# A change to a kernel

A Trainium2 kernel in raw Bass. Each change is traced through the code before it is run; then its result is given, and at the end why.

## The inputs

From the reference program:

~~~python
D_MODEL = 1024
BATCH = 1
SEQ = 512
DEPTH = 1
DEC_BATCH = 1
DEC_SEQ = 32
PAST_LEN = 512
CHUNK = 64
N_HEADS = 16
Q_LORA = 256
KV_LORA = 128
NOPE_DIM = 64
ROPE_DIM = 32
V_DIM = 64
QK_DIM = NOPE_DIM + ROPE_DIM
ROPE_THETA = 10000.0
Q_BLOCK = 128
LRU_WIDTH = D_MODEL
LRU_BLOCKS = 8
LRU_BLOCK_W = LRU_WIDTH // LRU_BLOCKS
LRU_CONV_W = 4
RG_C = 8.0
D_FF = 2816
FFN_CONV_W = 3
EPS = 1e-6
N_IN = Q_LORA + KV_LORA + ROPE_DIM + LRU_WIDTH + 2 * D_MODEL
IN_SPLITS = (Q_LORA,
             Q_LORA + KV_LORA,
             Q_LORA + KV_LORA + ROPE_DIM,
             Q_LORA + KV_LORA + ROPE_DIM + LRU_WIDTH,
             Q_LORA + KV_LORA + ROPE_DIM + LRU_WIDTH + D_MODEL)
kernel_name = 'hybrid_mla_rglru_convffn_stream_step'
~~~

The reference program's inputs, by name, type and shape:

~~~text
x_prompt: float32 [1, 512, 1024]
x_sample: float32 [1, 32, 1024]
cache_kv_latent: float32 [1, 1, 512, 128]
cache_k_rope: float32 [1, 1, 512, 32]
state_lru_h: float32 [1, 1, 1024]
state_lru_conv: float32 [1, 1, 3, 1024]
state_ffn_conv: float32 [1, 1, 2, 5632]
g_mix_norm: float32 [1, 1024]
w_in: float32 [1, 1024, 3488]
g_q_a: float32 [1, 256]
w_q_b: float32 [1, 256, 1536]
g_kv_a: float32 [1, 128]
w_kv_b: float32 [1, 128, 2048]
g_qn: float32 [1, 64]
g_qr: float32 [1, 32]
g_kn: float32 [1, 64]
g_kr: float32 [1, 32]
lru_conv_w: float32 [1, 4, 1024]
lru_conv_b: float32 [1, 1024]
w_rg: float32 [1, 8, 128, 128]
b_rg: float32 [1, 1024]
w_ig: float32 [1, 8, 128, 128]
b_ig: float32 [1, 1024]
lru_lambda: float32 [1, 1024]
w_out: float32 [1, 1024, 1024]
g_ffn_norm: float32 [1, 1024]
w_up: float32 [1, 1024, 5632]
ffn_conv_w: float32 [1, 3, 5632]
ffn_conv_b: float32 [1, 5632]
w_down: float32 [1, 2816, 1024]
~~~

## The kernel

This version passes the check below. Parts that the changes do not touch are left out, as marked.

~~~python
import numpy as np
import concourse.bass as bass
from concourse import mybir
from concourse.alu_op_type import AluOpType as ALU
F32 = mybir.dt.float32
F32R = mybir.dt.float32r
I32 = mybir.dt.int32
ACT = mybir.ActivationFunctionType
X = mybir.AxisListType.X
P = 128
D = 1024
KD = D // P
SEQ, DEC, PAST = 512, 32, 512
CHUNK = 64
NH, NOPE, ROPE, VD = 16, 64, 32, 64
QK = NOPE + ROPE
HR = ROPE // 2
QL, KVL = 256, 128
# ... lines 19 to 27 left out
S0 = SEQ + PAD
T = S0 + DEC
HT = T // 2
LEAD = 4
NK = SEQ + PAST + DEC
NKT = NK // P + 1
LASTP = P - DEC
NT = SEQ // P
TOK = [(i * P, 0, P) for i in range(NT)] + [(S0, LASTP, DEC)]
NTT = len(TOK)
# ... lines 38 to 44 left out
COLUMNS = {"U": LAT, "A": LAT + D, "B": LAT + 2 * D}
I_LAT, I_IN = 0, 4
I_G = I_IN + NF
I_OUT = I_G + 12
# ... lines 49 to 54 left out
NP_ = NH // 2
# ... lines 56 to 64 left out
        self.sem, self.n, self.term = sem, 0, 0
    def on(self, instruction, by=1):
# ... lines 67 to 85 left out
def layer(nc, i, c, o):
    from contextlib import ExitStack
    ctx = ExitStack()
    with ctx:
        base = 16512
        def at(name, shape, offset, dtype=F32):
# ... lines 92 to 100 left out
        ident = fixed("ident", [P, P])
        ones = fixed("ones", [P, P])
        rope = fixed("rope", [P, NTT, 2, ROPE])
        bc = fixed("bc", [P, KVL + QK + ROPE])
# ... lines 105 to 116 left out
        U = fixed("U", [P, KD, LEAD + T])
# ... lines 118 to 130 left out
        for s in range(2):
            kq_at.append(place)
            Kn.append(fixed(f"Kn{s}", [P, NKT, 2, NOPE]))
# ... lines 134 to 137 left out
        kqs = fixed("kqs", [P, NKT * 2 * NOPE])
        rot = at("rot", [P, 2, NTT, 2, ROPE], lru_at)
        v_at = place
        V = fixed("V", [P, 2, NKT, 3, VD])
        p_at = place
        Pn = fixed("Pn", [P, 3, SEQ])
        PT = fixed("PT", [P, 2, SEQ])
# ... lines 145 to 147 left out
        v1_at = v_at + NKT * 3 * VD * 4
        uc_at = [v1_at, v1_at + TB, lru_at, p_at, p_at + TB, p_at + 2 * TB]
        th_at = [v1_at + 2 * TB, None, lru_at + TB, kq_at[1], kq_at[1] + TB, kq_at[1] + 2 * TB]
        assert lru_at + 2 * TB <= v_at and kq_at[1] + 3 * TB <= kq_at[1] + (NKT * 2 * NOPE + NTT * 2 * QK) * 4
# ... lines 152 to 190 left out
        PS = ctx.enter_context(nc.psum_tensor("PS", [P, 8, 512], F32))
# ... lines 192 to 209 left out
        def sem(name):
            return ctx.enter_context(nc.semaphore(name))
# ... lines 212 to 229 left out
        s_latp, s_nn, s_krr = sem("latent_products"), sem("latent_normed"), sem("key_rotated")
# ... lines 231 to 235 left out
        s_tail, s_cut, s_h0 = sem("conv_tail_kept"), sem("sample_decay_cleared"), sem("sample_state_set")
        s_tra, s_gqr = sem("kq_columns_left"), sem("query_gain_scaled")
        s_gp, s_gf, s_gt = sem("gate_half_product"), sem("gate_half_evacuated"), sem("gate_tanh")
        s_stT, s_stc = sem("states_transposed"), sem("states_copied")
        s_clear = sem("cleared")
        s_kq, s_kqf = sem("kq_product"), sem("kq_evacuated")
        s_v, s_vf = sem("v_product"), sem("v_evacuated")
        s_kqs, s_kqm = sem("kq_squares"), sem("kq_mean")
        s_kn, s_qn, s_qr = sem("k_normed"), sem("q_normed"), sem("q_rotated")
        s_tr, s_trf = sem("kq_transposed"), sem("kq_columns")
# ... lines 246 to 251 stand in the diff
        s_gc, s_sg, s_h2, s_hh, s_hl = sem("gate_conv"), sem("gate_silu"), sem("hidden"), sem("hidden_hi"), sem("hidden_lo")
        s_yt, s_yn, s_ysample = sem("y_transposed"), sem("y_natural"), sem("last_sample_natural")
        block = ctx.enter_context(nc.Block())
        w_in_k = i["w_in"][0].rearrange("(k p) n -> p k n", p=P)
        w_out_k = i["w_out"][0].rearrange("(k p) n -> p k n", p=P)
        w_up_k = i["w_up"][0].rearrange("(k p) n -> p k n", p=P)
        w_down_k = i["w_down"][0].rearrange("(k p) n -> p k n", p=P)
        w_q_k = i["w_q_b"][0].rearrange("(k p) n -> p k n", p=P)
        raw3 = raw[:, :, :].rearrange("p s (k n) -> p s k n", k=KD)
        HP = PAST // 2
        R2 = 2 * DEC
# ... lines 263 to 268 stand in the diff
        def _(sp):
            sp.dma_start(ident[:, :], c["ident"]).then_inc(s_ident, 16)
            for t, (c0, p0, n) in enumerate(TOK):
                src = i["x_prompt"][0, c0:c0 + n, :] if t < NT else i["x_sample"][0]
                sp.dma_start(xnat[p0:, t, :], src).then_inc(s_xt[t], 16)
            for v0, name, n in ((V_GMIX, "g_mix_norm", 8), (V_CB, "lru_conv_b", 8), (V_BR, "b_rg", 8), (V_BI, "b_ig", 8),
                                (V_LAM, "lru_lambda", 8), (V_H0, "state_lru_h", 8), (V_GFF, "g_ffn_norm", 8), (V_GQA, "g_q_a", NQ)):
                src = i[name][0] if name == "state_lru_h" else i[name]
                sp.dma_start(vrows[v0:v0 + n, 0, :], src.rearrange("a (m p) -> (a m) p", p=P)).then_inc(s_rows, 16)
            sp.dma_start(vrows[V_CW:V_CW + 32, 0, :], i["lru_conv_w"][0].rearrange("j (m p) -> (j m) p", p=P)).then_inc(s_rows, 16)
            sp.dma_start(vrows[V_CS:V_CS + 24, 0, :], i["state_lru_conv"][0, 0].rearrange("j (m p) -> (j m) p", p=P)).then_inc(s_rows, 16)
# ... lines 280 to 287 left out
            def w_in_item(t):
                kind, n = FIRST[t - I_IN] if t < I_G else gate_of(t)
                sp.wait_ge(s_lo, t - 3)
                c0 = COLUMNS[kind] + n * P
                sp.dma_start(raw3[:, t % 4], w_in_k[:, :, c0:c0 + P]).then_inc(s_w[t % 4], 16)
            def w_out_item(t):
                c0 = (t - I_OUT) * P
                sp.wait_ge(s_lo, t - 3)
                sp.dma_start(raw3[:, t % 4], w_out_k[:, :, c0:c0 + P]).then_inc(s_w[t % 4], 16)
# ... lines 297 to 358 left out
            sp.dma_start(o[1][0][:, m * P:(m + 1) * P], ynat[0:DEC, m % 2, NT, :]).then_inc(s_ylast, 16)
# ... lines 360 to 365 left out
        def _(pool):
            step = Count(s_pool)
            pool.wait_ge(s_xt[NT], 16)
            pool.dma_start(bc[:, 0:KVL], i["g_kv_a"].broadcast_to([P, KVL])).then_inc(s_const, 16)
            pool.dma_start(bc[:, KVL + NOPE:KVL + QK], i["g_qr"].broadcast_to([P, ROPE])).then_inc(s_const, 16)
            pool.dma_start(bc[:, KVL + QK:], i["g_kr"].broadcast_to([P, ROPE])).then_inc(s_const, 16)
# ... lines 372 to 383 left out
            def store_latents():
                pool.wait_ge(s_const, 16 * 8)
                pool.wait_ge(s_nn, NTT)
# ... lines 387 to 391 left out
                nc.gpsimd.tensor_tensor(k2, krot[:, 2, :, :], krot[:, 3, :, :], ALU.add).then_inc(s_krr, 1)
                pool.wait_ge(s_krr, 2)
                for c0, n, dst_p, dst_s in ((QL, KVL, o[2], o[7]), (QL + KVL, ROPE, o[3], o[8])):
                    pool.dma_start(dst_p[0, 0].rearrange("(t p) n -> p t n", p=P), nat[:, 0:NT, c0:c0 + n]).then_inc(s_lout, 16)
                    pool.dma_start(dst_s[0, 0], nat[LASTP:P, NT, c0:c0 + n]).then_inc(s_lout, 16)
            store_latents()
            def scale_rotation():
                pool.wait_ge(s_krr, 2)
                pool.wait_ge(s_gqr, 1)
                for half in range(2):
                    g = bc[:, KVL + NOPE + half * HR:KVL + NOPE + (half + 1) * HR]
# ... lines 403 to 408 stand in the diff
                pool.wait_ge(s_qn, q + 1)
                for n in range(2):
                    by = rope[:, :, n, :].unsqueeze(2).to_broadcast([P, NTT, 2, ROPE])
                    step.on(nc.gpsimd.tensor_tensor(rot[:, n, :, :, :], qr, by, ALU.mult))
                pool.wait_ge(s_pool, step.value())
                nc.gpsimd.tensor_tensor(q1, rot[:, 0, :, :, 0:HR], rot[:, 1, :, :, HR:], ALU.subtract)
                nc.gpsimd.tensor_tensor(q2, rot[:, 1, :, :, 0:HR], rot[:, 0, :, :, HR:], ALU.add).then_inc(s_qr, 1)
            def mix(p):
                o_p, h_p = gate("A", p), U[:, p, LEAD:]
                pool.wait_ge(s_o, 3 * p + 3)
                pool.wait_ge(s_ri, p + 1)
# ... lines 420 to 422 left out
                nc.gpsimd.tensor_tensor(h_p, h_p, o_p, ALU.add).then_inc(s_mix, 1)
# ... lines 424 to 433 left out
            for n in range(4):
                conv_tail(n)
                pool.wait_ge(s_lrui, n + 1)
                lru_weights(n + 4)
            conv_tail(4)
            sample_starts(0)
            sample_starts(1)
            conv_tail(5)
            sample_starts(2)
            conv_tail(6)
# ... lines 444 to 449 stand in the diff
                if p + 1 < NP_:
                    rotate(p + 1)
                if p == 0:
                    sample_starts(6)
                    sample_starts(7)
                if p:
                    mix(p - 1)
            pool.wait_ge(s_ml, KD)
            nc.gpsimd.memset(x2ss[:, :], 0.0).then_inc(s_x2z, 1)
            pool.wait_ge(s_x2z, 1)
            with pool.Fori(0, 2) as it:
                for r in range(4):
                    pool.wait_ge(s_x2q, it * 4 + (r + 1))
                    pool.wait_ge(s_ss2, it * 4 + r)
                    nc.gpsimd.tensor_tensor(x2ss[:, :], x2ss[:, :], sq2[:, r % 2, :], ALU.add).then_inc(s_ss2, 1)
# ... lines 465 to 483 left out
            for m in range(KD - 2):
                pool.wait_ge(s_yn, 2 * m + 2)
                pool.dma_start(y_p[:, :, m * P:(m + 1) * P], ynat[:, m % 2, 0:NT, :]).then_inc(s_yout[m % 2], 16)
                pool.dma_start(o[1][0][:, m * P:(m + 1) * P], ynat[0:DEC, m % 2, NT, :]).then_inc(s_yout[m % 2], 16)
# ... lines 488 to 491 left out
        def _(act):
# ... lines 493 to 495 left out
            def split_hi(t, slot, loaded, n=KD * P):
# ... lines 497 to 499 left out
                nc.scalar.activation(hi[:, slot % 2, 0:n], raw[:, slot % 4, 0:n], ACT.Copy).then_inc(s_hi, 1)
            def rsqrt_guess(dst, src, sem_):
                link(nc.scalar.activation(dst, src, ACT.Ln))
                nc.scalar.activation(dst, dst, ACT.Exp, scale=-0.5).then_inc(sem_, 1)
            def xT_left(t):
                c0, _, n = TOK[t]
                act.wait_ge(s_xTd, t + 1)
                nc.scalar.activation(xT[:, 0:4, c0:c0 + n], PS[:, 2 * (t % 2), :].rearrange("p (k n) -> p k n", k=4)[:, :, 0:n],
                                     ACT.Copy).then_inc(s_xTa, 1)
            def x_hi(dst, k, g0):
                nc.scalar.activation(dst[:, k, :], xT[:, k, :], ACT.Copy, scale=vec[:, g0 + k:g0 + k + 1]).then_inc(s_xh, 1)
# ... lines 511 to 513 left out
            nc.scalar.activation(vec[:, 0:V_ALL], PS[:, 6, 0:V_ALL], ACT.Copy).then_inc(s_vec, 1)
# ... lines 515 to 522 left out
            for t, (c0, p0, n) in enumerate(TOK):
# ... lines 524 to 531 left out
            for t in range(NTT):
# ... lines 533 to 536 left out
                nc.scalar.activation(nat[:, t, :], PS[:, 3 + t, 0:LAT], ACT.Copy, scale=small[:, 3, t:t + 1])
# ... lines 538 to 540 left out
            def first_tap(g, n):
# ... lines 542 to 545 left out
                link(nc.scalar.activation(u_n[:, LEAD + S0 - 3:LEAD + S0], vec[:, V_CS:V_CS + 24].rearrange("p (j m) -> p m j", j=3)[:, n, :],
                                          ACT.Copy))
# ... lines 548 to 579 left out
            def latent_columns(t):
                c0, _, n = TOK[t]
                act.wait_ge(s_lt, t + 3)
                bank = PS[:, 4 + t, :]
                for a in range(NQ):
                    nc.scalar.activation(cqT[:, a, c0:c0 + n], bank[:, a * P:a * P + n], ACT.Copy, scale=vec[:, V_GQA + a:V_GQA + a + 1])
                nc.scalar.activation(latT[:, c0:c0 + n], bank[:, 2 * P:2 * P + n], ACT.Copy)
                nc.scalar.activation(KT[NOPE:QK, 0, c0:c0 + n], bank[NOPE:QK, 3 * P:3 * P + n], ACT.Copy).then_inc(s_lta, 1)
            def last_states():
# ... lines 589 to 591 left out
                nc.scalar.activation(st[:, 0:2, blocks].rearrange("p a n -> p n a"), ends, ACT.Copy).then_inc(s_ends, 1)
# ... lines 593 to 602 left out
            def evacuate_kq(q, u, bank):
# ... lines 604 to 609 left out
                if u < 3:
                    dst = Kn[q % 2][:, 4 * u:4 * u + tiles, :, :].rearrange("p t h n -> p (t h n)")
                    nc.scalar.activation(dst, PS[:, bank, 0:tiles * P], ACT.Copy).then_inc(s_kqf, 1)
                else:
                    t0 = 2 * (u - 3)
                    dst = Qn[q % 2][:, t0:t0 + tiles, :, :].rearrange("p t h n -> p (t h n)")
                    nc.scalar.activation(dst, PS[:, bank, 0:tiles * 2 * QK], ACT.Copy).then_inc(s_kqf, 1)
# ... lines 617 to 630 left out
            def evacuate_v(q, u, bank):
                if u == 0 and q >= 2:
                    act.wait_ge(s_pv, q * 9 - 9)
                act.wait_ge(s_v, q * 3 + (u + 1))
                tiles, p0 = (4, 0) if u < 2 else (1, LASTP)
                dst = V[p0:, q % 2, 4 * u:4 * u + tiles, 0:3:2, :]
                nc.scalar.activation(dst, PS[p0:, bank, 0:tiles * P].rearrange("p (t h n) -> p t h n", h=2, n=VD), ACT.Copy).then_inc(s_vf, 1)
            def value_ones(s):
# ... lines 639 to 643 left out
                full = NKT - 1
                nc.scalar.activation(V[:, s, 0:full, 1, :], ones[:, 0:VD].unsqueeze(1).to_broadcast([P, full, VD]), ACT.Copy)
                nc.scalar.activation(V[LASTP:, s, full, 1, :], ones[LASTP:, 0:VD], ACT.Copy)
                nc.scalar.activation(V[0:LASTP, s, full, :, :].rearrange("p h n -> p (h n)"), zero[0:LASTP, 0:1].to_broadcast([LASTP, 3 * VD]),
                                     ACT.Copy).then_inc(s_clear, 1)
            def exps(p, n):
# ... lines 650 to 656 left out
                else:
                    nc.scalar.activation(Pn[:, 2, 0:HP], bank[:, 0:HP], ACT.Exp, bias=sm[:, 2:3])
                    nc.scalar.activation(Pn[0:R2, 2, HP:HP + DEC], bank[0:R2, HP:HP + DEC], ACT.Exp, bias=sm[0:R2, 2:3]).then_inc(s_e, 1)
            def probs_columns(p, n):
                act.wait_ge(s_pt, p * 9 + (n + 1))
                if p or n >= 2:
                    act.wait_ge(s_pv, p * 9 + n - 1)
                b = (n + p) % 2
                w = width(n) if n < 8 else 2 * P + R2
                nc.scalar.activation(PT[:, b, 0:w], PS[:, 6 + b, 0:w], ACT.Copy).then_inc(s_ptf, 1)
            def head_sums(p, h):
                act.wait_ge(s_pv, 9 * p + 4 * (h + 1))
# ... lines 669 to 674 stand in the diff
                    act.wait_ge(s_used, I_OUT)
                nc.scalar.activation(mxh[:, m, :], U[:, m, LEAD:], ACT.Copy, scale=0.5).then_inc(s_mh, 1)
            def columns_left(q, v, bank):
                par, bank = q % 2, PS[:, bank, :]
                act.wait_ge(s_tr, q * 5 + (v + 1))
                if v < 2:
                    last = nc.scalar.activation(KT[0:NOPE, 2 * par + 1, v * 512:(v + 1) * 512], bank[NOPE:, :], ACT.Copy,
                                                scale=gkn[NOPE:, :])
                else:
                    if q == 0:
                        act.wait_ge(s_m2, KD)
                    last = nc.scalar.activation(QT[0:QK, 2 * par, 0:SEQ], bank[0:QK, :], ACT.Copy)
                last.then_inc(s_tra, 1)
            def attend(p):
                kq, following = p + 2 < NP_, p + 1 < NP_
# ... lines 690 to 727 left out
                            evacuate_v(p + 1, 0, 1)
                            act.wait_ge(s_gf, 2 * (fills(p)[0] - I_G) + 2)
                            gate_tanh(gate(*gate_of(fills(p)[0])))
                    if p == 6 and n >= 6:
                        mixed_hi(n - 6)
                    if p == 7 and n < 3:
                        mixed_hi(3 + n)
                    if p == 7 and n == 8:
                        mixed_hi(6)
                if following:
# ... lines 738 to 743 stand in the diff
                if g == 2:
                    latent_columns(0)
                    latent_columns(1)
                split_item(I_IN + g + 2)
                if kind != "U":
                    act.wait_ge(s_free, g + 1)
                    gate_tanh(gate(kind, n))
                if g >= 3:
                    lru_gates(g - 3)
                if g == 5:
# ... lines 754 to 782 left out
            for p in range(NP_):
                attend(p)
            mixed_hi(7)
            with act.Fori(0, 2) as it:
                for r in range(4):
# ... lines 788 to 791 left out
                    nc.scalar.activation(one(x2h, m, slice(None))[:, 0], x_m, ACT.Copy,
# ... lines 793 to 800 left out
            nc.scalar.activation(stT[0:64, :], PS[0:64, 7, 0:P], ACT.Copy).then_inc(s_stc, 1)
# ... lines 802 to 815 left out
            def y_natural(m, s):
                act.wait_ge(s_yt, m + 1)
                act.wait_ge(s_yout[s], 32 * (m // 2))
                nc.scalar.activation(ynat[:, s, 0:NT, :], PS[:, 4 + 2 * s, :].rearrange("p (a b) -> p a b", a=NT), ACT.Copy).then_inc(s_yn, 1)
                nc.scalar.activation(ynat[0:DEC, s, NT, :], PS[0:DEC, 5 + 2 * s, 0:P], ACT.Copy).then_inc(s_yn, 1)
            for m in range(KD):
# ... lines 822 to 825 left out
                if m == 0:
                    act.wait_ge(s_stT, 2)
                    st_rows = PS[0:2 * NU, 7, 0:2 * P].rearrange("p (a b) -> p a b", a=2)
                    nc.scalar.activation(st2T[0:2 * NU, :, :], st_rows, ACT.Copy).then_inc(s_stc, 1)
# ... lines 830 to 833 left out
            for part in range(2):
                act.wait_ge(s_yt, last + 1 + part)
                nc.scalar.activation(ynat[:, s, 2 * part:2 * part + 2, :], PS[:, (6, 0)[part], 0:2 * P].rearrange("p (a b) -> p a b", a=2), ACT.Copy).then_inc(s_yn, 1)
            act.wait_ge(s_ysample, 1)
            act.dma_start(o[1][0][:, last * P:(last + 1) * P], ynat[0:DEC, s, NT, :]).then_inc(s_ylast, 16)
        @block.vector
        def _(dve):
# ... lines 841 to 847 left out
            def newton(y, v, t):
                link(stt(t, y, -0.5, y, ALU.mult, ALU.mult))
                link(tt(t, t, v, ALU.mult))
                link(stt(y, t, 1.5, y, ALU.add, ALU.mult))
            def rsqrt(y, v, t):
                link(ts(y.bitcast(I32), v.bitcast(I32), -0.5, float(0x5F3759DF), ALU.mult, ALU.add))
                for _ in range(3):
                    newton(y, v, t)
            nc.vector.memset(xT[:, :, SEQ:S0], 0.0)
            nc.vector.memset(cqT[:, :, SEQ:S0], 0.0)
            nc.vector.memset(ones[:, :], 1.0)
            nc.vector.memset(zero[:, :], 0.0)
            nc.vector.memset(rsT[:, SEQ:S0], 1.0)
            nc.vector.memset(sums[:, SEQ:S0], 1.0)
            nc.vector.memset(small[0:LASTP, 2, NT:NTT], 1.0).then_inc(s_cpre, 1)
            for t, (c0, _, n) in enumerate(TOK):
                dve.wait_ge(s_xTd, t + 1)
                nc.vector.tensor_copy(xT[:, 4:8, c0:c0 + n], PS[:, 2 * (t % 2) + 1, :].rearrange("p (k n) -> p k n", k=4)[:, :, 0:n]).then_inc(s_xTv, 1)
# ... lines 866 to 873 left out
            link(ts(small[:, 2, 0:NTT], small[:, 2, 0:NTT], 1.0 / D, EPS, ALU.mult, ALU.add))
            rsqrt(small[:, 3, 0:NTT], small[:, 2, 0:NTT], small[:, 3, 8:8 + NTT])
            for t in range(NTT):
                last = ts(dgx[:, t, :], ident[:, :], small[:, 3, t:t + 1], None, ALU.mult)
# ... lines 878 to 881 left out
            nc.vector.tensor_copy(rsT[:, 0:SEQ], PS[:, 0, :])
            nc.vector.tensor_copy(rsT[:, S0:], PS[:, 1, 0:DEC]).then_inc(s_rs, 1)
# ... lines 884 to 889 left out
            link(ts(q, e, 2.0, None, ALU.add))
# ... lines 891 to 893 left out
            link(ts(acc, q2, 1.0 / 19, 1.0 / 17, ALU.mult, ALU.add))
            for d in (15, 13, 11, 9, 7, 5, 3, 1):
                link(tt(acc, acc, q2, ALU.mult))
                link(ts(acc, acc, 1.0 / d, None, ALU.add))
            link(tt(acc, acc, q, ALU.mult))
            link(ts(mxl_, lam, -1.0, 0.0, ALU.mult, ALU.max))
            link(stt(acc, acc, 2.0, mxl_, ALU.mult, ALU.add))
# ... lines 901 to 903 left out
            def latent_norms():
                dve.wait_ge(s_const, 16 * 8)
                ts(bc[:, KVL + NOPE:KVL + QK], bc[:, KVL + NOPE:KVL + QK], SCALE, None, ALU.mult).then_inc(s_gqr, 1)
                link(stt(gkn[:, :], gkn[:, :], SCALE, gqn[:, :], ALU.mult, ALU.mult))
                for a, n in enumerate((QL, KVL, ROPE)):
                    ms = small[:, 0, a * NTT:(a + 1) * NTT]
                    link(ts(ms, ms, 1.0 / n, EPS, ALU.mult, ALU.add))
                rsqrt(small[:, 1, 0:3 * NTT], small[:, 0, 0:3 * NTT], small[:, 2, 0:3 * NTT])
            def latent_tile(t):
                rs = [small[:, 1, a * NTT + t:a * NTT + t + 1] for a in range(3)]
                ts(nat[:, t, 0:QL], nat[:, t, 0:QL], rs[0], None, ALU.mult)
                stt(nat[:, t, QL:QL + KVL], nat[:, t, QL:QL + KVL], rs[1], bc[:, 0:KVL], ALU.mult, ALU.mult)
                stt(nat[:, t, QL + KVL:], nat[:, t, QL + KVL:], rs[2], bc[:, KVL + QK:], ALU.mult, ALU.mult).then_inc(s_nn, 1)
            def conv(n):
# ... lines 918 to 920 left out
                for j in (1, 2):
                    link(stt(c_n, u_n[:, 1 + j:1 + j + T], w[j], c_n, ALU.mult, ALU.add))
                stt(c_n, u_n[:, 4:4 + T], w[3], c_n, ALU.mult, ALU.add).then_inc(s_uc, 1)
            def lru_m2(n):
                dve.wait_ge(s_a2, n + 1)
                stt(th(n), a2[:, n % 3, :], 1.0, th(n), ALU.add, ALU.mult).then_inc(s_m2, 1)
            def recurrence(n):
                a_n = U[:, n, LEAD:]
                dve.wait_ge(s_h0, n + 1)
                nc.vector.tensor_tensor_scan(a_n, a_n, uc(n), 0.0, ALU.mult, ALU.add).then_inc(s_rec, 1)
# ... lines 931 to 937 left out
            def past_columns():
                dve.wait_ge(s_lt, 1)
                nc.vector.tensor_copy(latT[:, SEQ:SEQ + PAST], PS[:, 4, :]).then_inc(s_lte, 1)
                dve.wait_ge(s_lt, 2)
                nc.vector.tensor_copy(KT[NOPE:QK, 0, SEQ:SEQ + PAST], PS[NOPE:QK, 5, :]).then_inc(s_lte, 1)
            def latent_columns(t):
                c0, _, n = TOK[t]
                dve.wait_ge(s_lt, t + 3)
                bank = PS[:, 4 + t if t < NT else 0, :]
                for a in range(NQ):
                    ts(cqT[:, a, c0:c0 + n], bank[:, a * P:a * P + n], vec[:, V_GQA + a:V_GQA + a + 1], None, ALU.mult)
                k0 = c0 if t < NT else SEQ + PAST
# ... lines 950 to 953 left out
            NKH, NQH = 2 * NKT, 2 * NTT
            def key_sums(q):
                dve.wait_ge(s_kqs, q * 2 + 1)
                nc.vector.tensor_reduce(small[:, 0, 0:NKH], sq3, X, ALU.add).then_inc(s_kqm, 1)
            def query_sums(q):
                dve.wait_ge(s_kqs, q * 2 + 2)
                nc.vector.tensor_reduce(small[:, 0, NKH:NKH + NQH], sq4[:, :, 0:NOPE], X, ALU.add)
                link(nc.vector.tensor_reduce(small[:, 0, NKH + NQH:NKH + 2 * NQH], sq4[:, :, NOPE:], X, ALU.add))
                ts(small[:, 0, 0:NKH + NQH], small[:, 0, 0:NKH + NQH], 1.0 / NOPE, EPS, ALU.mult, ALU.add)
                ts(small[:, 0, NKH + NQH:NKH + 2 * NQH], small[:, 0, NKH + NQH:NKH + 2 * NQH], 1.0 / ROPE, EPS,
                   ALU.mult, ALU.add).then_inc(s_kqm, 1)
# ... lines 965 to 976 left out
            def columns(q, v, bank):
                par, bank = q % 2, PS[:, bank, :]
                dve.wait_ge(s_tr, q * 5 + (v + 1))
                if v < 3:
                    k0, c0, n = (v * 512, 0, 512) if v < 2 else (SEQ + PAST, LASTP, DEC)
                    for h in range(2 if v == 2 else 1):
                        ins = ts(KT[0:NOPE, 2 * par + h, k0:k0 + n], bank[h * NOPE:(h + 1) * NOPE, c0:c0 + n],
                                 gkn[h * NOPE:(h + 1) * NOPE, :], None, ALU.mult)
                        if v == 2:
                            ins = nc.vector.tensor_copy(QT[0:QK, 2 * par + h, S0:], bank[0:QK, P + h * DEC:P + (h + 1) * DEC])
                else:
                    ins = nc.vector.tensor_copy(QT[0:QK, 2 * par + 1, 0:SEQ], bank[0:QK, :])
                ins.then_inc(s_trf, 1)
            def row_max(p, n):
# ... lines 991 to 994 left out
                else:
                    link(nc.vector.tensor_reduce(sm[:, 3:4], bank[:, 0:HP], X, ALU.max, negate=True))
                    nc.vector.tensor_reduce(sm[0:R2, 4:5], bank[0:R2, HP:HP + DEC], X, ALU.max, negate=True)
                    link(nc.vector.tensor_copy(sm[0:R2, 5:6], sm[R2:, 3:4]))
                    link(tt(sm[0:R2, 2:3], sm[0:R2, 3:4], sm[0:R2, 4:5], ALU.min))
                    link(tt(sm[0:R2, 2:3], sm[0:R2, 2:3], sm[0:R2, 5:6], ALU.min))
                    nc.vector.tensor_copy(sm[R2:, 2:3], sm[0:R2, 2:3]).then_inc(s_mx, 1)
# ... lines 1002 to 1006 left out
                    dve.wait_ge(s_gp, item - I_G + 1)
                    if kind == "A" and m >= 3:
                        dve.wait_ge(s_mix, m - 2)
                else:
                    dve.wait_ge(s_used, item + 1)
                cols = slice(j * HT, (j + 1) * HT)
                tt(gate(kind, m)[:, cols], PS[:, j, 0:HT], rsT[:, cols], ALU.mult).then_inc(s_gf, 1)
            def gated_values(p, h):
                g_p = gate("A", p)[rows(h), 0:SEQ]
                dve.wait_ge(s_gt, gate_count("A", p))
# ... lines 1017 to 1023 stand in the diff
                    stt(g_p, g_p, 1.0, bank[rows(h), :], ALU.add, ALU.mult)
                    last = nc.vector.tensor_copy(sums[rows(h), S0:], bank[rows(1 - h), :])
                last.then_inc(s_o, 1)
            def gated_recurrence(p):
                h_p = U[:, p, LEAD:]
                dve.wait_ge(s_ends, 1)
                dve.wait_ge(s_gt, gate_count("B", p))
                stt(h_p, gate("B", p), 1.0, h_p, ALU.add, ALU.mult).then_inc(s_hb, 1)
            def sums_inverse(p, j):
                cols = slice(j * HT, (j + 1) * HT)
# ... lines 1034 to 1037 left out
                    ins.then_inc(s_ri, 1)
            def mixed_lo(m):
                dve.wait_ge(s_mh, m + 1)
                stt(mxl[:, m, :], U[:, m, LEAD:], 0.5, mxh[:, m, :].bitcast(F32), ALU.mult, ALU.subtract).then_inc(s_ml, 1)
            def attend(p):
                kq, following = p + 2 < NP_, p + 1 < NP_
                gate_items = fills(p)
                for n in range(9):
                    if n == 6 and following:
                        columns(p + 1, 4, 0)
                    if n < 7:
# ... lines 1049 to 1054 stand in the diff
                            inverse_roots(1)
                        elif following:
                            normalise_keys(p + 1)
                    if n == 1:
                        if p == 0:
                            normalise_keys(1)
                        elif following:
                            normalise_queries(p + 1)
                    if n == 2 and p == 0:
                        normalise_queries(1)
                    if n == 3:
# ... lines 1066 to 1098 left out
                    if n == 8:
                        if kq:
                            query_sums(p + 2)
                        if len(gate_items) == 2:
                            gate_half(gate_items[1], 1)
                    if p == 6 and n >= 6:
                        mixed_lo(n - 6)
                    if p == 7 and n < 3:
                        mixed_lo(3 + n)
                    if p == 7 and n == 8:
                        mixed_lo(6)
# ... lines 1110 to 1116 stand in the diff
                dst = U[:, n, LEAD:] if kind == "U" else gate(kind, n)
                tt(halves(dst), pair(g), halves(rsT[:, :]), ALU.mult).then_inc(s_free, 1)
            dve.wait_ge(s_nat, NTT)
            link(tt(lsq[:, :, :], nat[:, :, QL:], nat[:, :, QL:], ALU.mult))
            nc.vector.tensor_reduce(small[:, 0, NTT:2 * NTT], lsq[:, :, 0:KVL], X, ALU.add)
            link(nc.vector.tensor_reduce(small[:, 0, 2 * NTT:3 * NTT], lsq[:, :, KVL:], X, ALU.add))
            split_item(I_IN + 1)
            latent_norms()
            for g in range(9):
                kind, n = FIRST[g]
                evacuate_first(g)
# ... lines 1128 to 1175 left out
            recurrence(4)
            dve.wait_ge(s_rope4, 48)
            dve.wait_ge(s_m2, KD)
            columns(0, 0, 4)
            columns(0, 1, 5)
            columns(0, 2, 6)
            recurrence(5)
            columns(0, 4, 3)
            row_max(0, 0)
            row_max(0, 1)
# ... lines 1186 to 1191 stand in the diff
            o_p, h_p = gate("A", 7), U[:, 7, LEAD:]
            dve.wait_ge(s_o, 3 * NP_)
            link(tt(o_p, o_p, sums[:, :], ALU.mult))
            dve.wait_ge(s_hb, NP_)
            tt(h_p, h_p, o_p, ALU.add).then_inc(s_mix, 1)
            mixed_lo(7)
            with dve.Fori(0, 2) as it:
                for r in range(4):
                    m = it * 4 + r
                    x_m = one(xT, m, slice(None))[:, 0]
                    dve.wait_ge(s_used, it * 4 + (I_OUT + r + 1))
                    tt(halves(x_m), pair(r), halves(x_m), ALU.add).then_inc(s_free, 1)
# ... lines 1204 to 1209 left out
            ts(halves(nrm[:, 0, :]), PS[:, 4:6, 0:HT], 1.0 / D, EPS, ALU.mult, ALU.add).then_inc(s_ms, 1)
# ... lines 1211 to 1213 left out
            def up_block(it, b):
                carried = vec[:, F_S:F_S + 2 * NU].rearrange("p (s m) -> p m s", s=2)
                out_ = st2[:, :, :].rearrange("p (a b) m -> p m a b", a=2)
                for r in range(4):
                    j, is_value = divmod(r, 2)
                    u_r = upx[:, r, :]
                    dst = uct[:, 2 * is_value + j, :]
# ... lines 1221 to 1233 left out
                    link(ts(dst, u_r[:, 2:2 + T], w[0], bias if is_value else None, ALU.mult, ALU.add) if is_value
                         else ts(dst, u_r[:, 2:2 + T], w[0], None, ALU.mult))
                    link(stt(dst, u_r[:, 3:3 + T], w[1], dst, ALU.mult, ALU.add))
                    tail = u_r[:, LEAD + T - 72:].rearrange("p (a b) -> p a b", b=36)[:, :, 34:36]
                    step.on(nc.vector.tensor_copy(out_[:, bass.ds(it * 2 + (2 * b + m0), 1)][:, 0], tail))
                    stt(dst, u_r[:, 4:4 + T], w[2], dst, ALU.mult, ALU.add).then_inc(s_gc, 1)
# ... lines 1240 to 1242 left out
            for m in range(KD):
# ... lines 1244 to 1249 left out
                if m == KD - 1:
                    for j in range(2):
                        dve.wait_ge(s_used, I_DOWN + 3 * (m + 1) + j)
                        cols = slice(j * HT, (j + 1) * HT)
                        tt(yT[:, m % 2, cols], PS[:, 2 * (m % 2) + j, 0:HT], xT[:, m, cols], ALU.add).then_inc(s_free, 1)
                    break
                dve.wait_ge(s_used, I_DOWN + 3 * (m + 1))
                tt(halves(yT[:, m % 2, :]), pair(m), halves(xT[:, m, :]), ALU.add).then_inc(s_free, 1)
# ... lines 1258 to 1260 left out
            nc.vector.tensor_copy(ynat[0:DEC, s, NT, :], PS[0:DEC, 1, 0:P]).then_inc(s_ysample, 1)
        @block.tensor
        def _(pe):
            mm = nc.tensor.matmul
            def product(x_h, x_l, rank, items, ready=None, midway=None, at_k=KD - 1):
                total = items[-1][2] + items[-1][3]
                for t, slot, k0, nk in items:
                    pe.wait_ge(s_lo, t + 1)
                    for k in range(nk):
# ... lines 1270 to 1274 left out
                        for w, x, first in ((hi, x_h, True), (hi, x_l, False), (lo, x_h, False)):
                            for j in range(2):
                                last = mm(PS[:, 2 * rank + j, 0:HT], w[:, slot % 2, cols], x[:, k0 + k, j * HT:(j + 1) * HT],
                                          start=(k0 + k == 0 and first), stop=(k0 + k == total - 1 and w is lo))
                    last.then_inc(s_used, 1)
            def x_transpose(t):
# ... lines 1281 to 1285 left out
                for k in range(KD):
                    last = nc.tensor.transpose(PS[:, 2 * (t % 2) + k // 4, (k % 4) * P:(k % 4) * P + n],
                                               xnat[p0:, t, k * P:(k + 1) * P], ident[p0:, p0:])
# ... lines 1289 to 1293 left out
            for a, (c0, n) in enumerate(((0, V_N), (V_N, 2 * NU), (V_N + 2 * NU, 2 * NU), (V_N + 4 * NU, 2 * NU))):
                last = nc.tensor.transpose(PS[:, 6, c0:c0 + n], vrows[0:n, a, :], ident[0:n, 0:n])
            last.then_inc(s_vecT, 1)
            for t4 in range(4):
                pe.wait_ge(s_xl, 2 * t4 + 2)
                pe.wait_ge(s_lo, t4 + 1)
                for t, (c0, p0, n) in enumerate(TOK):
                    w0 = c0 - p0
                    for kk in range(2):
                        k = 2 * t4 + kk
                        cols = slice(kk * LAT, (kk + 1) * LAT)
                        for w, x in ((hi, xnh), (hi, xnl), (lo, xnh)):
                            last = mm(PS[:, 3 + t, 0:LAT], x[:, k, w0:w0 + P], w[:, t4 % 2, cols],
# ... lines 1307 to 1310 left out
                if t4 == 2:
                    pe.wait_ge(s_rsn, 1)
                    for t, (c0, p0, n) in enumerate(TOK):
                        dst = PS[:, 0, c0:c0 + n] if t < NT else PS[:, 1, 0:n]
                        last = mm(dst, ones[:, :], dgx[:, t, p0:p0 + n], start=True, stop=True)
# ... lines 1316 to 1320 left out
            def lru(n):
# ... lines 1322 to 1325 left out
                for a in range(2):
                    for j in range(2):
                        last = mm(PS[:, 4 + 2 * a + j, 0:HT], lruw[:, n % 4, a, :], uc(n)[:, j * HT:(j + 1) * HT], start=True, stop=True)
                last.then_inc(s_lru, 1)
            def past_transposes():
                pe.wait_ge(s_state, 32)
                pe.wait_ge(s_nat, 3)
                for t in range(PAST // P):
                    last = nc.tensor.transpose(PS[:, 4, t * P:(t + 1) * P], past[:, t, 0:P], ident[:, :])
                last.then_inc(s_lt, 1)
                for t in range(PAST // P):
                    last = nc.tensor.transpose(PS[0:QK, 5, t * P:(t + 1) * P], past[:, t, KVL + ROPE - QK:], ident[:, :])
                last.then_inc(s_lt, 1)
            def latent_transposes(t):
                _, p0, n = TOK[t]
                idn = ident[p0:, p0:]
# ... lines 1342 to 1345 left out
            def keys_queries(q, u, bank):
# ... lines 1347 to 1349 left out
                for a in range(TILES[u]):
                    if u < 3:
                        t = 4 * u + a
                        k0 = t * P if t < NKT - 1 else NK - P
                        last = mm(bank[:, a * P:(a + 1) * P], latT[:, k0:k0 + P], wkv[:, q % 2, 0, :], start=True, stop=True)
                    else:
                        c0, p0, n = TOK[2 * (u - 3) + a]
                        for k in range(NQ):
                            last = mm(bank[:, a * 2 * QK:(a + 1) * 2 * QK], cqT[:, k, c0 - p0:c0 - p0 + P], wq[:, q % 2, k, :],
                                      start=(k == 0), stop=(k == NQ - 1))
                last.then_inc(s_kq, 1)
            def transpose_kq(q, v, bank):
                par, bank = q % 2, PS[:, bank, :]
# ... lines 1363 to 1366 left out
                if v < 2:
                    for a in range(4):
                        last = nc.tensor.transpose(bank[:, a * P:(a + 1) * P],
                                                   Kn[par][:, 4 * v + a, :, :].rearrange("p h n -> p (h n)"), ident[:, :])
                elif v == 2:
                    nc.tensor.transpose(bank[:, 0:P], Kn[par][:, NKT - 1, :, :].rearrange("p h n -> p (h n)"), ident[:, :])
                    for h in range(2):
                        last = nc.tensor.transpose(bank[0:QK, P + h * DEC:P + (h + 1) * DEC], Qn[par][LASTP:, NT, h, :],
                                                   ident[LASTP:, LASTP:])
                else:
                    for a in range(4):
                        last = nc.tensor.transpose(bank[0:QK, a * P:(a + 1) * P], Qn[par][:, a, v - 3, :], ident[:, :])
                last.then_inc(s_tr, 1)
            def values_in(q, u, bank):
                if u == 0:
                    pe.wait_ge(s_wv[q % 2], 32 * (q // 2) + 32)
                for a in range(TILES[u]):
                    t = 4 * u + a
                    k0 = t * P if t < NKT - 1 else NK - P
                    last = mm(PS[:, bank, a * P:(a + 1) * P], latT[:, k0:k0 + P], wkv[:, q % 2, 1, :], start=True, stop=True)
                last.then_inc(s_v, 1)
            def gate_half(item, j):
                pe.wait_ge(s_lo, item + 1)
                for k in range(KD):
                    cols = slice(k * P, (k + 1) * P)
                    for w, x, first in ((hi, xnh, True), (hi, xnl, False), (lo, xnh, False)):
                        last = mm(PS[:, j, 0:HT], w[:, item % 2, cols], x[:, k, j * HT:(j + 1) * HT],
                                  start=(k == 0 and first), stop=(k == KD - 1 and w is lo))
                last.then_inc(s_used if j else s_gp, 1)
            def scores(p, n):
# ... lines 1397 to 1399 left out
                par, bank = p % 2, score_bank(p, n)
# ... lines 1401 to 1405 left out
                if n < 8:
                    w = width(n)
                    mm(bank[:, 0:w], QT[0:QK + NT, 2 * par + h, t * P:(t + 1) * P], KT[0:QK + NT, 2 * par + h, 0:w],
                       start=True, stop=True).then_inc(s_s, 1)
                else:
                    for h in range(2):
                        q_s, k_s = QT[0:QK, 2 * par + h, S0:], KT[0:QK, 2 * par + h, :]
                        r0, r1 = slice(h * DEC, (h + 1) * DEC), slice((2 + h) * DEC, (3 + h) * DEC)
                        mm(bank[r0, 0:HP], q_s, k_s[:, SEQ:SEQ + HP], start=True, stop=True)
                        mm(bank[r1, 0:HP], q_s, k_s[:, SEQ + HP:SEQ + PAST], start=True, stop=True)
                        last = mm(bank[r0, HP:HP + DEC], q_s, k_s[:, SEQ + PAST:], start=True, stop=True)
                    last.then_inc(s_s, 1)
            def transpose_probs(p, n):
# ... lines 1419 to 1424 left out
                for a in range(n % 4 + 1 if n < 8 else 2):
                    last = nc.tensor.transpose(bank[:, a * P:(a + 1) * P], Pn[:, n % 3, a * P:(a + 1) * P], ident[:, :])
                if n == 8:
                    last = nc.tensor.transpose(bank[:, 2 * P:2 * P + R2], Pn[0:R2, 2, HP + DEC - P:HP + DEC], ident[0:R2, 0:R2])
                last.then_inc(s_pt, 1)
            def values(p, n):
                h, t = divmod(n, 4)
                par, b = p % 2, (n + p) % 2
                pe.wait_ge(s_ptf, p * 9 + (n + 1))
                if n == 0:
                    pe.wait_ge(s_vf, p * 3 + 3)
                if n == 0 and p < 2:
                    pe.wait_ge(s_clear, p + 1)
                if n in (0, 4) and p:
                    pe.wait_ge(s_o, 3 * p - 2 + h)
                    pe.wait_ge(s_sum, 2 * p - 1 + h)
                if n < 8:
                    for a in range(t + 1):
# ... lines 1443 to 1455 stand in the diff
                    cols = slice(k * P, (k + 1) * P)
                    for w, x, first in ((hi, mxh, True), (hi, mxl, False), (lo, mxh, False)):
                        for j in range(2):
                            last = mm(PS[:, 2 * r + j, 0:HT], w[:, r, cols], x[:, k, j * HT:(j + 1) * HT],
                                      start=(k == 0 and first), stop=(k == KD - 1 and w is lo))
                return last
            def attend(p):
                kq, following = p + 2 < NP_, p + 1 < NP_
                gate_items = fills(p)
                first, second = gate_items[0] if gate_items else 0, gate_items[1] if len(gate_items) == 2 else 0
                for n in range(9):
                    if n < 7:
                        scores(p, n + 2)
# ... lines 1469 to 1474 stand in the diff
                                pe.wait_ge(s_kqf, 6 * (p + 2) + 5 + v)
                            else:
                                pe.wait_ge(s_vf, 3 * p + 2 + v)
                            transpose_kq(p + 1, v, v)
                    if n:
                        values(p, n - 1)
                    if p == NP_ - 1 and 1 <= n <= EARLY:
                        if n == 1:
                            pe.wait_ge(s_vf, 3 * NP_)
                            pe.wait_ge(s_trf, 4 * NP_)
# ... lines 1485 to 1535 left out
            for g, (kind, n) in enumerate(FIRST):
# ... lines 1537 to 1545 left out
                if g == 2:
                    pe.wait_ge(s_nat, NTT)
                    pe.wait_ge(s_nn, NTT)
# ... lines 1549 to 1573 left out
            values_in(0, 2, 7)
            pe.wait_ge(s_rope4, 48)
            pe.wait_ge(s_mask, 16 * 6)
            scores(0, 0)
            scores(0, 1)
            for p in range(NP_):
                attend(p)
            for r in range(2):
                if r:
                    pe.wait_ge(s_e, 9 * NP_)
                    pe.wait_ge(s_o, 3 * NP_ - 2)
# ... lines 1585 to 1590 stand in the diff
                pe.wait_ge(s_free, G_OUT + r - 1)
                product(mxh, mxl, r % 2, [(I_OUT + r, r, 0, KD)])
            nc.tensor.transpose(PS[0:64, 7, 0:P], st[:, :, :].rearrange("p a b -> p (a b)"), ident[:, :]).then_inc(s_stT, 1)
            def x2_sums():
                pe.wait_ge(s_ss2, KD)
                for j in range(2):
                    last = mm(PS[:, 4 + j, 0:HT], ones[:, :], x2ss[:, j * HT:(j + 1) * HT], start=True, stop=True)
                last.then_inc(s_x2t, 1)
            for r in range(4):
                pe.wait_ge(s_free, G_UP + min(r - 1, 0))
                if r == 2:
# ... lines 1602 to 1609 left out
            def y_transpose(m):
# ... lines 1611 to 1616 left out
                for t, (c0, _, n) in enumerate(TOK):
                    dst = PS[0:n, 4 + 2 * s, t * P:(t + 1) * P] if t < NT else PS[0:n, 5 + 2 * s, 0:P]
                    last = nc.tensor.transpose(dst, yT[:, s, c0:c0 + n], ident[:, :])
                last.then_inc(s_yt, 1)
            def last_product(m):
                x_parts = ((hi, hh), (hi, hl), (lo, hh))
                for j, q in ((None, 0), (None, 1), (0, 2), (1, 2)):
                    k0, slot = KD * q, (3 * m + q) % 2
                    pe.wait_ge(s_lo, I_DOWN + 3 * m + q + 1)
                    for k in range(k0, min(k0 + KD, KF)):
                        cols = slice((k - k0) * P, (k - k0 + 1) * P)
                        for n, (w, x) in enumerate(x_parts):
                            for jj in (0, 1) if j is None else (j,):
                                last = mm(PS[:, 2 * (m % 2) + jj, 0:HT], w[:, slot, cols], x[:, k, jj * HT:(jj + 1) * HT],
# ... lines 1631 to 1634 left out
            def last_y(m):
                s = m % 2
                pe.wait_ge(s_yn, 2 * m - 2)
                for part in range(2):
                    pe.wait_ge(s_free, G_DOWN + m + 1 + part)
                    for t, (c0, _, n) in list(enumerate(TOK))[2 * part:2 + 3 * part]:
                        dst = PS[0:n, (6, 0)[part], t % 2 * P:(t % 2 + 1) * P] if t < NT else PS[0:n, 1, 0:P]
                        last = nc.tensor.transpose(dst, yT[:, s, c0:c0 + n], ident[:, :])
                    last.then_inc(s_yt, 1)
            for m in range(KD):
# ... lines 1645 to 1651 left out
                if m == 0:
                    pe.wait_ge(s_gc, NU)
                    pe.wait_ge(s_stc, 1)
                    for a in range(2):
                        last = nc.tensor.transpose(PS[0:2 * NU, 7, a * P:(a + 1) * P],
                                                   st2[:, 2 * a:2 * a + 2, :].rearrange("p a b -> p (a b)"), ident[:, :])
# ... lines 1658 to 1664 left out
_OUTS = [(1, SEQ, D), (1, DEC, D),
         (1, 1, SEQ, KVL), (1, 1, SEQ, ROPE), (1, 1, D), (1, 1, 3, D), (1, 1, 2, 2 * FF),
         (1, 1, DEC, KVL), (1, 1, DEC, ROPE), (1, 1, D), (1, 1, 3, D), (1, 1, 2, 2 * FF)]
def constants():
# ... lines 1669 to 1678 left out
    return {"ident": np.eye(P, dtype=np.float32), "rope": rope.reshape(P, -1), "kmask": kmask, "qmask": qmask}
# ... lines 1680 to 1698 left out
~~~

## The check

Each version is built for the chip and then run in the instruction-level simulator with its race detector on. The run must end, and the outputs must be finite and agree with the reference within bounds. A version can fail by a data race, a semaphore race, a deadlock, NaN or inf, wrong values, a read of memory that it has not written, or a refusal by the build. The simulator fills memory that was never written with NaN and refuses most reads of bytes that still belong to an earlier tile. The race detector takes semaphore waits and drains, with what follows from them, as order. Queue order serves between TensorE's matmuls and transposes, except in the row-tile case below; on another engine it does not order a compute instruction's write after an earlier compute instruction's read, whatever the distance. It also counts as data races, when nothing orders them, two engines on one PSUM bank and 32-partition quadrant, reads included; two matmuls from different row tiles of one tiling mode into one bank and quadrant; and two Pool instructions in which different Q7 cores both read or both write the same 16 partitions, the cores being counted from each operand's start partition. A wait on an engine's compute instruction covers its earlier compute instructions. Most reads of SBUF or PSUM bytes last written under another tensor's name are refused, padding included.

## Change 1, to the kernel above

~~~diff
--- before.py
+++ after.py
@@ -246,6 +246,7 @@
         s_s, s_mx, s_e = sem("scores"), sem("score_max"), sem("exps")
         s_pt, s_ptf = sem("probs_transposed"), sem("probs_columns")
         s_pv, s_o, s_sum, s_ri = sem("values"), sem("gated_values"), sem("exp_sums_copied"), sem("exp_sums_inverse")
+        s_fold, s_es, s_sv = sem("sample_fold_ready"), sem("sample_parts_copied"), sem("sample_values")
         s_hb, s_mix, s_mh, s_ml = sem("gated_recurrence"), sem("mixed"), sem("mixed_hi"), sem("mixed_lo")
         s_x2q, s_ss2, s_x2t = sem("x2_squares"), sem("x2_squares_added"), sem("x2_sums")
         s_x2z = sem("x2_sums_cleared")
@@ -263,6 +264,8 @@
         TILES = (4, 4, 1, 2, 2, 1)
         def width(n):
             return (n % 4 + 1) * P if n < 8 else HP + DEC
+        SP0 = 2 * P + R2
+        fold = bc[:, 0:R2]
         def one(t, n, *rest):
             return t[(slice(None), bass.ds(n, 1)) + rest] if not isinstance(n, int) else t[(slice(None), slice(n, n + 1)) + rest]
         @block.sync
@@ -403,6 +406,9 @@
                     g = g.unsqueeze(1).unsqueeze(1).to_broadcast([P, NTT, 2, HR])
                     step.on(nc.gpsimd.tensor_tensor(rope[:, :, :, half * HR:(half + 1) * HR], rope_in[:, :, :, :], g, ALU.mult))
                 pool.wait_ge(s_pool, step.value())
+            def sample_fold():
+                pool.wait_ge(s_nn, NTT)
+                nc.gpsimd.tensor_tensor(fold, ident[:, 0:R2], ident[:, R2:], ALU.add).then_inc(s_fold, 1)
             def rotate(q):
                 qr = Qn[q % 2][:, :, :, NOPE:]
                 q1, q2 = Qn[q % 2][:, :, :, NOPE:NOPE + HR], Qn[q % 2][:, :, :, NOPE + HR:]
@@ -444,6 +450,7 @@
             conv_tail(7)
             scale_rotation()
             rotate(0)
+            sample_fold()
             for n in range(3, 6):
                 sample_starts(n)
             for p in range(NP_):
@@ -669,6 +676,10 @@
                 if h == 0 and p:
                     act.wait_ge(s_mix, p)
                 nc.scalar.activation(sums[rows(h), 0:SEQ], values_bank(h)[rows(1 - h), :], ACT.Copy).then_inc(s_sum, 1)
+            def sample_parts(p):
+                b = p % 2
+                act.wait_ge(s_pv, 9 * p + 9)
+                nc.scalar.activation(PT[:, b, SP0:SP0 + P], PS[:, 6 + b, SP0:SP0 + P], ACT.Copy).then_inc(s_es, 1)
             def mixed_hi(m):
                 act.wait_ge(s_mix, m + 1)
                 if m == 0:
@@ -738,6 +749,7 @@
                     evacuate_v(p + 1, 1, 0)
                     evacuate_v(p + 1, 2, 1)
                 head_sums(p, 1)
+                sample_parts(p)
             for g, (kind, n) in enumerate(FIRST[:10]):
                 if kind == "U":
                     first_tap(g, n)
@@ -1017,7 +1029,7 @@
                 dve.wait_ge(s_pv, 9 * p + 4 * (h + 1))
                 stt(g_p, g_p, 1.0, values_bank(h)[rows(h), :], ALU.add, ALU.mult).then_inc(s_o, 1)
             def gated_sample(p):
-                dve.wait_ge(s_pv, 9 * p + 9)
+                dve.wait_ge(s_sv, p + 1)
                 for h in range(2):
                     bank = PS[:, 6 + p % 2, SEQ - R2 + h * DEC:SEQ - R2 + (h + 1) * DEC]
                     g_p = gate("A", p)[rows(h), S0:]
@@ -1049,6 +1061,8 @@
                         row_max(p, n + 2)
                     elif following:
                         row_max(p + 1, n - 7)
+                    if n == 0 and p:
+                        gated_sample(p - 1)
                     if n == 0:
                         if p == 0:
                             query_sums(1)
@@ -1110,7 +1124,6 @@
                 gated_values(p, 1)
                 if kq:
                     inverse_roots(p + 2)
-                gated_sample(p)
             def evacuate_first(g):
                 kind, n = FIRST[g]
                 dve.wait_ge(s_used, I_IN + g + 1)
@@ -1186,6 +1199,7 @@
             key_sums(1)
             for p in range(NP_):
                 attend(p)
+            gated_sample(7)
             sums_inverse(7, 0)
             sums_inverse(7, 1)
             dve.wait_ge(s_ri, NP_)
@@ -1443,13 +1457,20 @@
                         last = mm(values_bank(h)[:, t * P:(t + 1) * P], V[:, par, a, h:h + 2, :].rearrange("p h n -> p (h n)"),
                                   PT[:, b, a * P:(a + 1) * P], start=(a == 0), stop=(a == t))
                 else:
-                    for h in range(2):
-                        dst = PS[:, 6 + b, SEQ - R2 + h * DEC:SEQ - R2 + (h + 1) * DEC]
-                        for a in range(5):
-                            c0 = (a % 2) * P + (a // 2) * R2 + h * DEC if a < 4 else 2 * P + h * DEC
-                            last = mm(dst, V[:, par, 4 + a, h:h + 2, :].rearrange("p h n -> p (h n)"), PT[:, b, c0:c0 + DEC],
-                                      start=(a == 0), stop=(a == 4))
+                    for a in range(3):
+                        for g in range(4 if a < 2 else 2):
+                            tile, h = 4 + a + 2 * (g // 2) if a < 2 else NKT - 1, g % 2
+                            c0 = a * P + g * DEC
+                            last = mm(PS[g * DEC:(g + 1) * DEC, 6 + b, SP0:SP0 + P], PT[:, b, c0:c0 + DEC],
+                                      V[:, par, tile, h:h + 2, :].rearrange("p h n -> p (h n)"),
+                                      start=(a == 0), stop=(a == (1 if g >= 2 else 2)))
                 last.then_inc(s_pv, 1)
+            def sample_values(p):
+                b = p % 2
+                if p == 0:
+                    pe.wait_ge(s_fold, 1)
+                pe.wait_ge(s_es, p + 1)
+                mm(PS[:, 6 + b, SEQ - R2:SEQ], PT[:, b, SP0:SP0 + P], fold, start=True, stop=True).then_inc(s_sv, 1)
             def output_product(r, k0, nk):
                 for k in range(k0, k0 + nk):
                     pe.wait_ge(s_ml, k + 1)
@@ -1469,6 +1490,8 @@
                     elif following:
                         scores(p + 1, n - 7)
                     transpose_probs(p, n)
+                    if n == 0 and p:
+                        sample_values(p - 1)
                     if following and n == 3:
                         for v in range(2):
                             if kq:
@@ -1585,6 +1608,8 @@
                     pe.wait_ge(s_sum, 2 * NP_ - 1)
                 pe.wait_ge(s_lo, I_OUT + r + 1)
                 output_product(r, 0 if r else EARLY, KD - 1 if r else KD - 1 - EARLY)
+                if r == 0:
+                    sample_values(NP_ - 1)
             for r in range(2):
                 output_product(r, KD - 1, 1).then_inc(s_used, 1)
             for r in range(2, KD):
~~~

### Trace

1. Hunks, in order.
- Semaphores `s_fold`, `s_es`, `s_sv` are added.
- `SP0 = 2 * P + R2` = 320 and `fold = bc[:, 0:R2]`, 64 columns of the old `g_kv_a` bytes.
- Pool gets `sample_fold()`, which writes `fold` from `ident`; it is called after `rotate(0)`.
- ScalarE gets `sample_parts(p)`: PSUM bank 6+p%2, columns 320:448, into the same columns of `PT[:, p%2]`; called at the end of `attend(p)`.
- `gated_sample` waits on `s_sv` instead of `s_pv`. It moves from the end of `attend(p)` to n=0 of `attend(p+1)`, and for p=7 to after the loop.
- TensorE `values(p, 8)` is rewritten to write 320:448 in four 32-partition strips. `sample_values(p)` writes 448:512 and is called at n=0 of the next `attend`, or after the r=0 output product.

2. Column arithmetic. R2=64, so the probabilities of n=8 fill 0:320 (`w = 2 * P + R2`), the parts 320:448 and the result 448:512 (`SEQ - R2`). These tile one 512-column bank exactly. `PT` is `[P, 2, SEQ]`, so 320:448 is inside it.

3. Does the new `values(p, 8)` pair the same columns with the same V tiles? Removed code: a=0..3 used tile 4+a at `(a%2)*128 + (a//2)*64 + h*32`; a=4 used tile 8 at `256 + h*32`. New code: a=0 has g=0,1 on tile 4 at 0,32 and g=2,3 on tile 6 at 64,96. a=1 has tiles 5 and 7 at 128,160,192,224. a=2 has g=0,1 on tile NKT-1 at 256,288. NK=1056, so NKT=9 and that is tile 8. The pairing is equal.

4. Flags. Strips g=0,1 start at a=0 and stop at a=2; g=2,3 start at a=0 and stop at a=1. Four groups are open together in one bank. Would one start clear another's bits? Each strip is exactly one quadrant (partitions 32g to 32g+31), and the Trainium skill's PSUM page says groups in different quadrants of one bank are independent. All strips use K=128, so no two row tiles differ; different column tiles may share a bank.

5. Operand legality. Stationary `PT[:, b, c0:c0+32]` gives 32 output rows; moving `V[:, par, tile, h:h+2, :]` gives 128 columns. Output starts at 0, 32, 64, 96, matching column tiles; printed `scores` already places output at 96 via `r1`. Both operands are F32. V tile 8 is whole: `value_ones` zeroes rows 0:LASTP and writes the ones of the rest, and `evacuate_v` fills the values from LASTP. PT 256:320 is written on all 128 partitions, as the transpose of 128 columns of Pn.

6. The fold. `fold[k, j]` is ident[k, j] + ident[k, j+64], so it is 1 at k=j and k=j+64. With the copied parts stationary, output[m, h*32+q] is the sum of part rows h*32+q and 64+h*32+q, that is g=h plus g=h+2. Those are the tiles 4,5,8 and 6,7 of head h. Output is [128, 64] at 448:512, with V's column order h:h+2 on the partitions as before. `gated_sample` reads `SEQ - R2 + h * DEC`, so layout and values agree.

7. Are the bytes of `fold` free and ordered? The printed reader of `bc[:, 0:KVL]` is `latent_tile`, whose last instruction increments `s_nn`; `sample_fold` waits `s_nn` for all NTT. The DMA into bc is covered by Pool's earlier `wait_ge(s_const, 16 * 8)`. The rotation gain and `g_kr` lie at KVL and above, disjoint from 0:64. `ident` had its DMA long before; `s_nn` follows the latent chain, which comes from matmuls on transposes made with `ident`. Both inputs and the output are SBUF on partitions 0..127, so every Q7 core stays on its own lanes. An overlay of bc by a tensor in the left-out allocations cannot be ruled out from the print; nothing printed makes one. PE waits `s_fold` 1 at p=0, which covers later p.

8. `sample_parts(p)`, p=0: waits `s_pv` 9, the last matmul of values(0,8). It writes PT[0, 320:448]. Earlier reads there belong to values(0,2) and values(0,6), which read 0:384; these are earlier in PE order, so covered. The bank is 6; PE may meanwhile run transpose (1,0), which `(n + p) % 2` puts in bank 7. No collision. Middle, p=3: `s_pv` 36, bank 7; transpose (4,0) uses bank 6. Last, p=7: `s_pv` 72, bank 7.

9. PT reuse. probs_columns(p+1, 1) writes PT[p%2, 0:256], disjoint from 320:448. probs_columns(p+1, 3) writes 0:512; it waits `s_pv` (p+1)*9+2, which is values(p+1,1), issued after `sample_values(p)`. MATMULs complete in program order, so that read is over.

10. Bank reuse. Transpose (p+1, 1) returns to bank 6+p%2. On PE it follows `sample_values(p)`. It must also follow DVE's `gated_sample(p)` read; its waits (1419 to 1424) are left out. Does the move break a wait placed there? The `s_o` order per p remains gated_values 0, gated_values 1, gated_sample, since the sample of p runs at n=0 of p+1, before gated_values(p+1, 0). A wait for 3(p+1) at transpose n=1 keeps its meaning. Printed `values` waits 3p-2 and 3p-1 at n=0 and 4, both for gated_values, and also keep theirs. A wait for 3(p+1) at transpose n=0 would close a cycle, but n=0 uses the other bank and needs none.

11. Deadlock for p=1 at n=0. PE: scores(1,2), transpose_probs(1,0), then `s_es` 1. ScalarE: end of attend(0) waits `s_pv` 9, from values(0,8), issued by PE before transpose (1,0). DVE: row_max(1,2) needs scores(1,2), already issued, then `s_sv` 1. row_max(1,0) and row_max(1,1) ran in attend(0) at n=7,8, so exps(1,0) is not behind gated_sample(0). No cycle in the printed lines.

12. p=7. PE r=0 needs `s_ml` up to 7: mixed_lo(6) at p=7, n=8, from mix(6), which needs `s_o` 21, from gated_sample(6) at n=0 of attend(7). Then `sample_values(7)` waits `s_es` 8, posted by ScalarE before its mixed_hi(7). DVE's gated_sample(7) gets `s_sv` 8, then sums_inverse, then `s_ml` 8 for `output_product(r, KD - 1, 1)`. The r=1 wait is `s_o` 22, gated_values(7,0), independent of the sample. It closes. Bank 7's next printed user, the `st` transpose, follows products gated by `s_free`, which DVE posts later.

13. `sums[:, S0:]`: gated_sample(p) must follow mix(p-1)'s read. `s_sv` comes from `s_es`, after ScalarE's head_sums(p,0), which waited `s_mix` p. It must precede sums_inverse(p): printed n=0..2 of attend hold no such call, and for p=7 it follows directly as before. mix(p) waits `s_o` 3p+3, still the sample's count.

14. Weighing. Indices, flags and the fold algebra reproduce the old sum; PT, bank and `sums` reuse are covered by printed waits, except the bank's guard in transpose_probs, which is left out but whose count order survives. The riskiest new access is the bank read of `gated_sample` a phase later, ordered after the matmul by `dve.wait_ge(s_sv, p + 1)`. The forecast is a pass.

Verdict before the run: it passes the check (chance of passing: 83 in 100).

### Result

The version passed the check.

## Why change 1 passed

A near version failed with a data race:

~~~text
RaceCondition: Serialization hazard (Pool instruction with Q7 core 4 reading SBUF partitions 64-79 then Pool instruction with Q7 core 0 reading SBUF partitions 64-79): the earlier instruction is Pool instruction #61 and engine Pool is only synchronized with Pool instructions through #59 when the current instruction issues; two Q7 cores both reading, or both writing, the same 16 SBUF partitions at the same time can corrupt data and hang the Pool engine (seen on trn2 hardware). Make the Pool engine wait for the earlier instruction's completion before it issues the current one.
Earlier instruction:
[cut]
~~~

From that version to this one:

~~~diff
--- before.py
+++ after.py
@@ -409,6 +409,5 @@
             def sample_fold():
                 pool.wait_ge(s_nn, NTT)
-                nc.gpsimd.tensor_copy(fold[0:R2, :], ident[0:R2, 0:R2])
-                nc.gpsimd.tensor_copy(fold[R2:, :], ident[R2:, R2:]).then_inc(s_fold, 1)
+                nc.gpsimd.tensor_tensor(fold, ident[:, 0:R2], ident[:, R2:], ALU.add).then_inc(s_fold, 1)
             def rotate(q):
                 qr = Qn[q % 2][:, :, :, NOPE:]
~~~

The riskiest new lines are the Pool instructions that build `fold`. Operands that start at different partitions and overlap can put different Q7 cores on the same 16 partitions. This version writes `nc.gpsimd.tensor_tensor(fold, ident[:, 0:R2], ident[:, R2:], ALU.add)`: one instruction whose inputs and output all start at partition 0 and cover 128, so each core stays on its own 16 partitions, as do the neighbouring full-height Pool instructions.

The near version used two copies; the second, `nc.gpsimd.tensor_copy(fold[R2:, :], ident[R2:, R2:])`, starts at partition 64. Cores being counted from the operand's start (a rule of the check and the message), core 0 there serves 64-79, which core 4 serves in an instruction starting at 0. The message names that pair: core 4, then core 0, both reading 64-79, with Pool synchronised only through #59 while the earlier instruction is #61. The later one is the second copy, the only line of the diff whose operands start at 64. The first copy covers only partitions 0 to 63, so the earlier one is likely the last full-height Pool instruction before it, in `rotate(0)`; the message's listing is cut.

The sum is right too: `fold[k, j]` is 1 at k=j and k=j+64, so one product adds the two partial sums of each head.

On a chip. No chip run of this version is shown, and a pass in the simulator leaves that open.

The trace in hindsight. The forecast was right. Step 7 decided the Pool question: all operands of `sample_fold` lie on partitions 0 to 127, so cores keep their own lanes. Steps 3, 4 and 6 carry the values: the tile pairing, four one-quadrant groups and the fold recount correctly. Step 12 recounts correctly as well: for r=0, `output_product(r, 0 if r else EARLY, KD - 1 if r else KD - 1 - EARLY)` ends at k=6, so `s_ml` 7 and its source mixed_lo(6) are right. No step of the trace is found false against the printed lines. The pass settles, in the simulator, the doubts of steps 7 and 10: an overlay of `bc` and the unprinted bank guard.

To carry over. When a Pool instruction is added, compare the start partitions of its operands with those of the Pool instructions before it: a start at 64 after a start at 0 that reaches past partition 63, both read or both written, with no completion wait or explicit drain between, puts two Q7 cores on the same 16 partitions.
